# Hybrid recurrence and attention block with modulation and product-key expert layer

A Trainium2 kernel in raw Bass, and a series of changes to it. Each change is traced through the code, then its result is given.

The kernel keeps 256 tokens of 2048 channels as 16 tiles of 128 partitions and gives each engine one hand-ordered instruction stream. Weights and modulation tiles arrive by DMA through rings; the Tensor engine multiplies split high and low parts, while Scalar, Vector and Pool prepare those parts, and Scalar and Vector drain PSUM. For each normalisation, Vector's `mean_root` writes the mean square plus `EPS` into `ms`, Pool's `root` raises it to the power -0.5 into `rstd`, and Vector then scales the tokens. Six modulation vectors pass through `ps_modcol`; `s_modcol` counts them, and `s_modread` counts reads of them. Named semaphores carry every order between engines, and the `Steps` helper makes Vector and Scalar wait for their own earlier results.

## The inputs

The reference program's inputs, by name, type and shape:

~~~text
x: float32 [1, 256, 2048]
c: float32 [1, 2048]
w_mod: float32 [1, 2048, 12288]
b_mod: float32 [1, 12288]
norm_mix: float32 [1, 2048]
norm_ffn: float32 [1, 2048]
w_in: float32 [1, 2048, 5376]
conv_w: float32 [1, 4, 768]
conv_b: float32 [1, 768]
lru_w_rec: float32 [1, 6, 128, 128]
lru_b_rec: float32 [1, 768]
lru_w_in: float32 [1, 6, 128, 128]
lru_b_in: float32 [1, 768]
lru_lambda: float32 [1, 768]
rel_bias: float32 [32, 6]
gnorm_lru: float32 [1, 768]
gnorm_swa: float32 [1, 768]
gnorm_sb: float32 [1, 512]
w_out: float32 [1, 2048, 2048]
peer_wq: float32 [1, 2048, 2048]
peer_subkeys: float32 [1, 8, 2, 128, 128]
peer_u: float32 [1, 16384, 2048]
peer_v: float32 [1, 16384, 2048]
final_norm: float32 [2048]
~~~

## The kernel

This version passes the check below. Parts that the changes do not touch are left out, as marked.

~~~python
import math
from contextlib import ExitStack
import concourse.bass as bass
import numpy as np
from concourse import mybir
P = 128
F32 = mybir.dt.float32
F32R = mybir.dt.float32r
I32 = mybir.dt.int32
U32 = mybir.dt.uint32
ALU = mybir.AluOpType
ACT = mybir.ActivationFunctionType
AX = mybir.AxisListType
T = 256
TT = T // P
D = 2048
KD = D // P
EPS = 1e-6
LRU_N, SWA_H, SB_H = 6, 6, 4
CONV_W = 4
LRU_C = 8.0
HEAD_SCALE = 128.0 ** -0.5
PATTERNS = ((128, 1), (512, 4), (2048, 16))
BUCKETS, MAX_DIST = 32, 2048
NEG_INF = -1e30
TAKEN = -3.0e38
PEER_H, TOPK = 8, 16
HC = 2 * PEER_H
NB = 128
XA, QC, KC, VC, QB, KB, VB, GA, NZ = 0, 6, 10, 14, 18, 24, 30, 36, 42
N_OUT = NZ
N_WQ = N_OUT + KD
N_U = N_WQ + KD
W_RING = 4
# ... lines 35 to 38 left out
M_ALL = M_G2 + KD
M_RING = 2
M_RING0 = 4
GB = 2
FIRST = 12
EARLY = 20
LAG = 24
NV = NB // GB
assert LAG % (4 * GB) == 0
TAILS = LAG // GB // 4
V_TAIL = NV - 4 * TAILS + 2
GT = 4
TQ = 4
TW = T // TQ
SPREADS = T // GT
HOT_RING = 4
PAR = {}
# ... lines 56 to 61 left out
N_PAR = _at
CST = {"ident": (0, P), "iota": (P, P)}
N_CST = 2 * P
MIX = {"after": (0, P), "strict": (P, T), "bar": (P + T, T), "times": (P + 2 * T, T)}
N_MIX = P + 3 * T
N_SHIFT = T + P
class Steps:
    def __init__(self, engine, sem):
        self.engine, self.sem, self.n = engine, sem, 0
    def did(self, ins):
        ins.then_inc(self.sem, 1)
        self.n += 1
        return self.n
    def settle(self, n=None):
        self.engine.wait_ge(self.sem, self.n if n is None else n)
def hybrid_block(nc, xT, par, cst, mixc, shifts, relb, wmod, wst, lruw, subk, vtab, rel_dram, gates_dram, res_dram, out):
    ctx = ExitStack()
    with ctx:
        def sem(name):
            return ctx.enter_context(nc.semaphore(name))
        base = (nc.sbuf_base + 31) // 32 * 32
        size = (nc.sbuf_usable_end - base) // 4 - 8
        ctx.enter_context(nc.sbuf_tensor("slab", [P, size], F32))
        def at(name, kb, shape, dt=F32):
            assert kb * 256 + int(np.prod(shape)) <= size, name
            return nc.alloc_sbuf_tensor_at(name, [P, *shape], dt, offset=base + int(kb * 1024))
# ... lines 88 to 166 left out
        ps = ctx.enter_context(nc.psum_tensor("ps", [P, 8, 512], F32))
        def banks(b, *shape):
            n = int(np.prod(shape))
            flat = ps[:, b:b + (n + 511) // 512, :].rearrange("p a b -> p (a b)")[:, 0:n]
            names = "abcd"[:len(shape)]
            if len(shape) == 1:
                return flat
            return flat.rearrange(f"p ({' '.join(names)}) -> p {' '.join(names)}",
                                  **{names[i]: shape[i] for i in range(1, len(shape))})
        ps_w = [banks(0, T), banks(1, T)]
        ps_modcol = banks(7, 3, KD)
# ... lines 178 to 188 left out
        ps_y1 = [banks(6, 512), banks(7, 512)]
        def pcol(name, i=0, n=None):
            a, w = PAR[name]
            return par_sb[:, a + i:a + i + (w - i if n is None else n)]
        def mixcol(name, i=0):
            a, w = MIX[name]
            return mix_sb[:, a + i:a + w]
        ident, iota = cst_sb[:, 0:P], cst_sb[:, P:2 * P]
        csil = small[:, 0:KD]
        tiny = [small[:, 32 + 8 * i:32 + 8 * i + LRU_N] for i in range(8)]
        decay = small[:, 96:96 + LRU_N]
        ndecay = small[:, 104:104 + LRU_N]
        exponent = small[:, 144:145]
        stat = small[:, 112:112 + 4 * 8]
        def tile_of(tensor, i):
            return tensor[:, bass.ds(i, 1)].rearrange("p o t -> p (o t)")
        s_par, s_cst, s_x, s_rel, s_lruw, s_subk = (sem(n) for n in (
            "par_loaded", "cst_loaded", "x_loaded", "rel_loaded", "lru_weights_loaded", "subkeys_loaded"))
        s_w = [sem(f"w_loaded{i}") for i in range(W_RING)]
        s_m0 = [sem(f"first_mod_loaded{i}") for i in range(M_RING0)]
        s_m = [sem(f"mod_loaded{i}") for i in range(M_RING)]
        s_v = [sem(f"v_loaded{i}") for i in range(2 * GB)]
        s_g = [sem(f"gates_loaded{i}") for i in range(2)]
        s_spill, s_back = sem("x1_stored"), sem("x1_loaded")
        s_dve, s_act = sem("dve_steps"), sem("act_steps")
        s_ones, s_silu_e, s_lam = sem("ones_set"), sem("silu_exp"), sem("lambda_steps")
        s_sq, s_ssq, s_ms, s_root = sem("squared"), sem("square_sums"), sem("mean_squares"), sem("roots")
        s_xn, s_coef, s_h = sem("x_normed"), sem("coef_ready"), sem("h_lo_tiles")
        s_relw, s_relps, s_relrow, s_reld, s_relt = (sem("relbias_spread"), sem("relbias_in_psum"), sem("relbias_rows"),
                                                     sem("relbias_rows_stored"), sem("relbias_by_place"))
        s_exp = sem("exponent_set")
        s_h0 = sem("x_times_root")
        s_modlast = sem("last_shift1_quarters")
        s_modacc, s_modcol, s_modread = sem("mod_tiles_added"), sem("mod_columns"), sem("mod_columns_read")
        s_wmm, s_wev = sem("chunk_products"), sem("chunks_evacuated")
        s_conv, s_gate, s_sig, s_a = sem("conv_done"), sem("gates_in_psum"), sem("sigmoids"), sem("a_and_tanh")
        s_var, s_sqrt, s_gelu = sem("lru_scale_squared"), sem("lru_scale"), sem("gate_branch_done")
        s_vt, s_vev = sem("v_transposed"), sem("v_evacuated")
        s_sl, s_slr, s_sm, s_se, s_sp = (sem("swa_logits"), sem("swa_logits_read"), sem("swa_shifted"),
                                         sem("swa_exp"), sem("swa_probs"))
        s_spt, s_spe, s_so = sem("swa_probs_transposed"), sem("swa_probsT_ready"), sem("swa_out")
        s_bz, s_bzr, s_bln, s_bsp = sem("sb_scores"), sem("sb_scores_read"), sem("sb_log"), sem("sb_softplus")
        s_baf, s_bx, s_bex, s_bp, s_bo = (sem("sb_after"), sem("sb_exponent"), sem("sb_expd"), sem("sb_weights"),
# ... lines 232 to 247 left out
        def stretch(engine, n0, n1, body, per=4):
            if n1 - n0 >= 2 * per:
                assert (n1 - n0) % per == 0
                with engine.Fori(0, (n1 - n0) // per) as i:
                    for j in range(per):
                        body((n0 + j) % per, i * per + (n0 + j), i, n0 + j)
            else:
                for n in range(n0, n1):
                    body(n % per, n, 0, n)
        def turns(i, n, ring, per=4):
            return i * (per // ring) + (n // ring + 1)
        @block.sync
        def _(sp):
            sp.dma_start(par_sb[:], par).then_inc(s_par, 16)
            sp.dma_start(x0[:], xT).then_inc(s_x, 16)
            def load_mod0(slot, n):
                sp.dma_start(mod_ring0[:, slot], wmod[bass.ds(n, 1)].rearrange("o p n -> (o p) n")).then_inc(s_m0[slot], 16)
            def load_w(slot, n):
                sp.dma_start(wraw[:, slot], wst[bass.ds(n, 1)].rearrange("o p k c -> (o p) k c")).then_inc(s_w[slot], 16)
# ... lines 267 to 272 left out
            def next_mod0(j, n, i, k):
                sp.wait_ge(s_modacc, n - M_RING0 + 1)
                load_mod0(j, n)
            stretch(sp, M_RING0, M_G1, next_mod0)
            sp.dma_start(lw[:], lruw).then_inc(s_lruw, 16)
            sp.wait_ge(s_w[W_RING - 1], 16)
            def load_mod(j, n, i, k):
                if not (isinstance(n, int) and n < M_G1 + M_RING):
                    sp.wait_ge(s_modacc, n - M_RING + 1)
                sp.dma_start(mod_ring[:, k % 2], wmod[bass.ds(n, 1)].rearrange("o p n -> (o p) n")).then_inc(s_m[k % 2], 16)
            for n in range(M_G1, M_G1 + 4):
# ... lines 284 to 288 left out
            sp.dma_start(subk_sb[:], subk).then_inc(s_subk, 16)
            sp.wait_ge(s_wev, N_WQ)
            sp.dma_start(res_dram, res[:]).then_inc(s_spill, 16)
            stretch(sp, M_G2 + 8, M_ALL, load_mod)
            def load_v(j, n):
                sp.dma_start(vraw[:, j], vtab[bass.ds(n, 1)].rearrange("o p d -> (o p) d")).then_inc(s_v[j], 16)
            def load_g(half, n):
                sp.dma_start(gring[:, half].rearrange("p q b t -> p q (b t)"),
                             gates_dram[:, :, bass.ds(n * GB, GB), :].rearrange("q a b t -> a q (b t)")).then_inc(s_g[half], 16)
# ... lines 298 to 303 left out
            def next_group(half, n):
                sp.wait_ge(s_pm, n - 1)
                load_g(half, n)
                sp.wait_ge(s_vmm, n * 4 - 4)
                for j in range(GB):
                    load_v(half * GB + j, n * GB + j)
# ... lines 310 to 320 left out
            def load_tail(slot, n):
                sp.dma_start(wraw[:, slot].rearrange("p k c -> p (k c)"),
                             vtab[bass.ds(n, 1)].rearrange("o p d -> (o p) d")).then_inc(s_w[slot], 16)
# ... lines 324 to 348 left out
        def _(pe):
            mm = nc.tensor.matmul
            flip = nc.tensor.transpose
            def three(dst, hi, lo, src_hi, src_lo, first, last):
                mm(dst, hi, src_hi, start=first, stop=False)
                mm(dst, hi, src_lo, start=False, stop=False)
                return mm(dst, lo, src_hi, start=False, stop=last)
# ... lines 356 to 369 left out
            def sum_squares(dst, sq, tiles):
                for i, kk in enumerate(tiles):
                    r = mm(dst, ones[:], sq[:, kk, :], start=(i == 0), stop=(i == len(tiles) - 1))
                r.then_inc(s_ssq, 1)
# ... lines 374 to 379 left out
            r.then_inc(s_relps, 1)
            def mod_columns(col, acc, by_quarters=False):
                for kk in range(KD):
                    if by_quarters and kk % 4 == 0:
                        pe.wait_ge(*((s_modlast, kk // 4 + 1) if kk // 4 < 3 else (s_modacc, M_G1)))
                    r = mm(ps_modcol[:, col, kk:kk + 1], mod_acc[acc][:, kk * P:(kk + 1) * P], ones[:, 0:1],
                           start=True, stop=True)
                r.then_inc(s_modcol, 1)
            pe.wait_ge(s_ms, 1)
            pe.wait_ge(s_modacc, KD)
            mod_columns(0, 0)
            pe.wait_ge(s_coef, 1)
# ... lines 392 to 397 left out
            pe.wait_ge(s_conv, 1)
            pe.wait_ge(s_modread, 1)
            for g in range(2):
                for n in range(LRU_N):
# ... lines 402 to 404 left out
            def turn_values(first, rounds):
                for g, (z0, h0) in enumerate(rounds):
                    for i in range(4):
                        tt, h = first[g][i]
                        r = flip(ps_vt[g][:, i, :], z[:, z0 + h, tt * P:(tt + 1) * P], ident)
                    r.then_inc(s_vt, 1)
# ... lines 411 to 417 left out
            turn_values([[(0, h) for h in range(4)], [(1, h) for h in range(4)]], [(VC, SWA_H)] * 2)
            pe.wait_ge(s_modacc, M_S2)
            mod_columns(2, 0)
            stretch(pe, 18, 26, chunk)
            pe.wait_ge(s_bsp, 2)
# ... lines 423 to 437 left out
            pe.wait_ge(s_bx, 2)
            pe.wait_ge(s_modread, 2)
            for h in range(SWA_H):
                r = mm(ps_l1[:, h, :], z[:, QB + h, P:T], z[:, KB + h, :], start=True, stop=True)
# ... lines 442 to 466 left out
            r.then_inc(s_so, 1)
            pe.wait_ge(s_modacc, M_C2)
            mod_columns(0, 1)
            pe.wait_ge(s_sq, 2)
            sum_squares(ps_ssq[2], squares1, range(12, 16))
# ... lines 472 to 474 left out
            sum_squares(ps_ssq[1], squares1, range(6, 12))
            def x1_square(tile, n, first=False, last=False):
                pe.wait_ge(s_sqk, n)
                r = mm(ps_ssq[2], ones[:], sq_ring[:, tile % 4, :], start=first, stop=last, skip_group_check=True)
                return r
            def out_chunk(j, n, i, k):
                chunk(j, n, i, k, src=y_hi, tiles=(s_ylo, 0) if k == N_OUT else None)
                if k > N_OUT:
                    r = x1_square((k - N_OUT - 1) % 4, n - N_OUT, first=(k == N_OUT + 1 and isinstance(n, int)))
                    r.then_inc(s_ssq, 1)
            pe.wait_ge(s_modread, 3)
            for n in range(N_OUT, N_OUT + 4):
                out_chunk(n % 4, n, 0, n)
            stretch(pe, N_OUT + 4, N_OUT + 12, out_chunk)
            for n in range(N_OUT + 12, N_WQ):
                if n == N_OUT + 12:
                    pe.wait_ge(s_modacc, M_G2)
                    mod_columns(1, 0)
                out_chunk(n % 4, n, 0, n)
            x1_square(3, KD, last=True).then_inc(s_ssq, 1)
            pe.wait_ge(s_subk, 16)
            def scores(hc):
                pe.wait_ge(s_wev, N_WQ + hc + 1)
                if hc >= 4:
                    pe.wait_ge(s_scr, hc - 3)
                for tt in range(TT):
                    r = mm(ps_sc[hc % 4][:, tt, :], qry[:, hc % 4, tt * P:(tt + 1) * P], subk_sb[:, hc, :],
                           start=True, stop=True)
                r.then_inc(s_sc, 1)
            for hc in range(HC):
                chunk((N_WQ + hc) % 4, N_WQ + hc, 0, N_WQ + hc, src=h_hi, tiles=None if hc else (s_h, KD))
                if hc:
                    scores(hc - 1)
            def h2_chunk(j, n, i, k):
                chunk(j, n, i, k, src=h_hi)
            h2_chunk(N_U % 4, N_U, 0, N_U)
            scores(HC - 1)
            for n in range(N_U + 1, N_U + 4):
                h2_chunk(n % 4, n, 0, n)
            pe.wait_ge(s_modacc, M_ALL)
            mod_columns(2, 1)
            stretch(pe, N_U + 4, N_U + FIRST, h2_chunk)
            for tt in range(TT):
                pe.wait_ge(s_pk, tt + 1)
                for i in range(3):
                    r = flip(ps_spread[tt][:, i, :], pick_t[:, tt, i].rearrange("p h k -> p (h k)"), ident)
                r.then_inc(s_pkt, 1)
            pe.wait_ge(s_pkr, 2)
            def spread(r_, n, first=False):
                pe.wait_ge(s_hot, n + 1)
                if not first:
                    pe.wait_ge(s_gev, n - (HOT_RING - 1))
                for t in range(GT):
                    r = mm(ps_spread[r_][:, t, :], hot_a[:, r_, t, :], hot_b[:, r_, t, :], start=True, stop=True)
                r.then_inc(s_gmm, 1)
            per = SPREADS // (EARLY - FIRST)
            pe.wait_ge(s_modread, 5)
            def chunk_and_spreads(j, n, i, k):
                def between(kk):
                    if (kk + 1) % (KD // per) == 0:
                        m = (k - N_U - FIRST) * per + kk // (KD // per)
                        spread(m % HOT_RING, i * (4 * per) + m, first=(m < HOT_RING and isinstance(n, int)))
                chunk(j, n, i, k, src=h_hi, between=between)
            for n in range(N_U + FIRST, N_U + FIRST + 4):
                chunk_and_spreads(n % 4, n, 0, n)
            stretch(pe, N_U + FIRST + 4, N_U + EARLY, chunk_and_spreads)
            def u_block(j, n, i, k):
                pe.wait_ge(s_wlo, n - (N_U + EARLY - 1))
                pe.wait_ge(s_wev, n - 1)
                for kk in range(KD):
                    r = three(ps_w[k % 2], whi[:, j, kk, :], wlo[:, j, kk, :], h_hi[:, kk, :], h_lo[:, kk, :],
                              kk == 0, kk == KD - 1)
                r.then_inc(s_wmm, 1)
            for n in range(N_U + EARLY, N_U + LAG):
                u_block(n % 4, n, 0, n)
            v_ring = [(vhi[b], vlo[:, b]) for b in range(2 * GB)]
            w_ring = [tuple(w[:, (N_U + NB + b) % W_RING].rearrange("p k c -> p (k c)") for w in (whi, wlo))
                      for b in range(W_RING)]
            def v_group(half_, n, split, blocks, first=False, last=False):
                pe.wait_ge(s_plo, n + 1)
                for j in range(GB):
                    pe.wait_ge(split[0], split[1] + (j + 1))
                    wh, wl = phi[:, half_, j, 0:P], plo[:, half_, j, 0:P]
                    for u in range(4):
                        vh, vl = (v[:, u * 512:(u + 1) * 512] for v in blocks[j])
                        mm(ps_y0[u], wh, vh, start=(first and j == 0), stop=False, skip_group_check=True)
                        mm(ps_y0[u], wh, vl, start=False, stop=False, skip_group_check=True)
                        r = mm(ps_y0[u], wl, vh, start=False, stop=(last and j == GB - 1), skip_group_check=True)
                if last:
                    r.then_inc(s_y0mm, 1)
                for u in range(4):
# ... lines 566 to 574 left out
            def from_v(g, n, m, **kw):
                v_group(g, n, (s_vlo, m * GB), v_ring[g * GB:g * GB + GB], **kw)
            def from_w(g, n, m, **kw):
                v_group(g, n, (s_wlo, m - (N_U + EARLY)), w_ring[g * GB:g * GB + GB], **kw)
            loops = (NB - LAG) // (2 * GB)
            for g in range(2):
# ... lines 581 to 584 left out
            with pe.Fori(1, loops) as i:
                for g in range(2):
# ... lines 587 to 589 left out
                    from_v(g, i * 2 + g, i * 2 + g)
            def turn(i, last=False):
                for g in range(2):
                    from_v(g, i * 4 + (V_TAIL - 2 + g), i * 2 + (V_TAIL - 2 + g))
                for g in range(2):
                    from_w(g, i * 4 + (V_TAIL + g), i * (2 * GB) + (N_U + NB + g * GB), last=(last and g == 1))
            with pe.Fori(0, TAILS - 1) as i:
                turn(i)
            turn(TAILS - 1, last=True)
            pe.wait_ge(s_y0e, 4)
            pe.wait_ge(s_yadd, NV * 4)
# ... lines 601 to 608 left out
                r.then_inc(s_ssq, 1)
        @block.scalar
        def _(act):
            A = nc.scalar.activation
            own = Steps(act, s_act)
            act.wait_ge(s_par, 16)
            A(csil, pcol("c"), ACT.Exp, scale=-1.0).then_inc(s_silu_e, 1)
            own.did(A(tiny[0], pcol("lam"), ACT.Abs))
            own.settle()
            A(tiny[1], tiny[0], ACT.Exp, scale=-1.0).then_inc(s_lam, 1)
            act.wait_ge(s_x, 16)
            A(squares0[:], x0[:], ACT.Square).then_inc(s_sq, 1)
            act.wait_ge(s_relps, 1)
            A(rel_rows[:], ps[:, 0:SWA_H, 0:N_SHIFT], ACT.Copy).then_inc(s_relrow, 1)
            def load_w(slot, n):
                act.dma_start(wraw[:, slot], wst[bass.ds(n, 1)].rearrange("o p k c -> (o p) k c")).then_inc(s_w[slot], 16)
            def chunk_hi(i, k):
                act.wait_ge(s_w[k % 4], turns(i, k, W_RING) * 16)
                for half in range(2):
                    kk = slice(half * (KD // 2), (half + 1) * (KD // 2))
                    A(chi[:, k % 2, kk], wraw[:, k % 4, kk], ACT.Copy).then_inc(s_chi, 1)
            def multiplied(j, n, i, k):
                act.wait_ge(s_wmm, n + 1)
                load_w(j, n + 4)
                if k < N_U + EARLY - 2:
                    chunk_hi(i, k + 2)
            act.wait_ge(s_modacc, M_G1 - 3)
            for n in range(W_RING):
                load_w(n, n)
            act.wait_ge(s_h0, 1)
            chunk_hi(0, 0)
            def h_upper(dst, shift, base):
                for kk in range(KD):
                    act.wait_ge(s_xn, base + kk + 1)
                    A(dst[:, kk, :], hid[:, kk, :], ACT.Identity, bias=modv[:, shift, kk:kk + 1]).then_inc(s_hhi, 1)
            act.wait_ge(s_modread, 1)
            h_upper(h1_hi, 0, 0)
            chunk_hi(0, 1)
            def evac(j, n, i, k):
                multiplied(j, n, i, k)
                A(tile_of(z, n if k < GA else n - GA), ps_w[k % 2], ACT.Copy).then_inc(s_wev, 1)
# ... lines 650 to 707 left out
            act.wait_ge(s_spt, 2)
            A(pt0[:, :, P:T], ps_pt1[:, 0], ACT.Copy).then_inc(s_spe, 1)
            A(pt1[:], ps_pt1[:, 1], ACT.Copy).then_inc(s_spe, 1)
            stretch(act, 41, 42, evac)
            act.wait_ge(s_wev, NZ)
            A(z[:, 0:LRU_N], z[:, 0:LRU_N], ACT.Gelu_apprx_tanh).then_inc(s_gelu, 1)
            act.wait_ge(s_yc, 1)
            A(squares1[:, 12:16], yc[:], ACT.Square).then_inc(s_sq, 1)
            act.wait_ge(s_ya, 1)
            A(squares1[:, 0:6], hid[:, 0:6], ACT.Square).then_inc(s_sq, 1)
            act.wait_ge(s_yb, 1)
            A(squares1[:, 6:12], hid[:, 6:12], ACT.Square).then_inc(s_sq, 1)
            for kk in range(KD):
                act.wait_ge(s_y, kk + 1)
                A(y_hi[:, kk, :], hid[:, kk, :], ACT.Copy).then_inc(s_yhi, 1)
            def square_tile(j, n, i, k):
                multiplied(j, n, i, k)
                act.wait_ge(s_wev, n + 1)
                if not (isinstance(n, int) and n < N_OUT + 4):
                    act.wait_ge(s_ssq, n - (N_OUT + 4) + 1 + 4)
                A(sq_ring[:, (k - N_OUT) % 4, :], tile_of(res, n - N_OUT), ACT.Square).then_inc(s_sqk, 1)
            for n in range(N_OUT, N_OUT + 4):
                square_tile(n % 4, n, 0, n)
            stretch(act, N_OUT + 4, N_WQ, square_tile)
            h_upper(h_hi, 3, KD)
            def score_out(hc):
                act.wait_ge(s_sc, hc + 1)
                A(score[:, :, hc, :], ps_sc[hc % 4], ACT.Copy).then_inc(s_scr, 1)
            for hc in range(HC):
                multiplied((N_WQ + hc) % 4, N_WQ + hc, 0, N_WQ + hc)
                if hc >= 4:
                    act.wait_ge(s_sc, hc - 3)
                A(qry[:, hc % 4, :], ps_w[hc % 2], ACT.Copy).then_inc(s_wev, 1)
                if hc:
                    score_out(hc - 1)
            def gelu(n, k, b):
                act.wait_ge(s_wmm, n + 1)
                A(tile_of(act_u, b % LAG), ps_w[k % 2], ACT.Gelu_apprx_tanh).then_inc(s_wev, 1)
            def early_gelu(b):
                n = N_U + b
                multiplied(n % 4, n, 0, n)
                gelu(n, n, b)
# ... lines 750 to 758 left out
            for tt in range(TT):
                act.wait_ge(s_pkt, tt + 1)
                A(picks[:, :, tt * P:(tt + 1) * P], ps_spread[tt][:, 0:3], ACT.Copy).then_inc(s_pkr, 1)
            per = SPREADS // (EARLY - FIRST)
            for q in range(TQ):
                if q >= 2:
# ... lines 765 to 775 left out
            def w_hi(j, n, i, k):
                act.wait_ge(s_w[j], turns(i, k, W_RING) * 16)
                A(whi[:, j], wraw[:, j], ACT.Copy).then_inc(s_whi, 1)
            def v_hi(b, i, m):
                act.wait_ge(s_v[b], i * 16 + (m + 1) * 16)
                A(vhi[b], vraw[:, b], ACT.Copy).then_inc(s_vhi, 1)
            def p_hi(half_, n):
                act.wait_ge(s_pm, n + 1)
                A(phi[:, half_], praw[:, half_], ACT.Copy).then_inc(s_phi, 1)
            act.wait_ge(s_gst[2], 16)
            for n in range(N_U + EARLY, N_U + LAG):
                w_hi(n % 4, n, 0, n)
            for b in range(EARLY, LAG):
                gelu(N_U + b, b, b)
                if b < EARLY + GB:
                    n = N_U + b + 4
                    w_hi(n % 4, n, 0, n)
# ... lines 793 to 815 left out
            def v_next(g, i, n, m):
                for j in range(GB):
                    v_hi(g * GB + j, i, m)
                p_hi(g, n)
            def w_next(g, i):
                for j in range(GB):
                    k = N_U + NB + g * GB + j
                    w_hi(k % 4, 0, i, k)
                p_hi(g, i * 4 + (V_TAIL + g))
# ... lines 825 to 828 left out
                w_next(1, i)
                v_next(0, i, i * 4 + (V_TAIL + 2), turn + 1)
            v_next(1, 0, NV - 3, turn + TAILS - 1)
            w_next(0, TAILS - 1)
            w_next(1, TAILS - 1)
            act.wait_ge(s_y0mm, 1)
            for u in range(4):
                A(y0[:, u * 512:(u + 1) * 512], ps_y0[u], ACT.Copy).then_inc(s_y0e, 1)
            act.wait_ge(s_vmm, NV * 4)
            for kk in range(KD):
                act.wait_ge(s_x2, kk + 1)
                A(squares3[:, kk, :], res2[:, kk, :], ACT.Square).then_inc(s_sqk, 1)
        @block.vector
        def _(dve):
            V = nc.vector
            own = Steps(dve, s_dve)
            def mean_root(srcs, sums, n):
                dve.wait_ge(s_ssq, sums)
                m = len(srcs)
                for i, (src, width) in enumerate(srcs):
                    r = V.tensor_scalar(ms[:, i, :], src, 1.0 / width, EPS, ALU.mult, ALU.add)
                    if i < m - 1:
                        own.did(r)
                own.settle()
                r.then_inc(s_ms, 1)
                dve.wait_ge(s_root, n)
            V.memset(ones[:], 1.0).then_inc(s_ones, 1)
            dve.wait_ge(s_silu_e, 1)
            own.did(V.tensor_scalar(csil, csil, 1.0, None, ALU.add)); own.settle()
            own.did(V.reciprocal(csil, csil)); own.settle()
            own.did(V.tensor_tensor(csil, csil, pcol("c"), ALU.mult)); own.settle()
            def add_mod(q, kk, tile, loaded, done, first):
                dve.wait_ge(*loaded)
                col = csil[:, kk:kk + 1] if isinstance(kk, int) else csil[:, bass.ds(kk, 1)]
                if first:
                    V.tensor_scalar(mod_acc[q][:], tile, col, None, ALU.mult).then_inc(s_modacc, 1)
                else:
                    dve.wait_ge(s_modacc, done)
                    V.scalar_tensor_tensor(mod_acc[q][:], tile, col, mod_acc[q][:], ALU.mult,
                                           ALU.add).then_inc(s_modacc, 1)
            def mod0(j, n, i, k):
                add_mod(k // KD, i * 4 + k % KD, mod_ring0[:, j], (s_m0[j], turns(i, k, M_RING0) * 16), n, k % KD == 0)
            def mod_one(j, n, i, k):
                part, kk = (k - M_G1) // KD, (k - M_G1) % KD
                add_mod(part % 2, i * 4 + kk, mod_ring[:, k % 2], (s_m[k % 2], i * 32 + ((k - M_G1) // 2 + 1) * 16), n,
                        kk == 0)
            for n in range(4):
                mod0(n, n, 0, n)
            mean_root([(banks(7, T), D)], 1, 1)
            V.tensor_tensor(hid[:], x0[:], rstd[:, 0:1, :].to_broadcast([P, KD, T]), ALU.mult).then_inc(s_h0, 1)
            dve.wait_ge(s_rel, 32)
            V.tensor_copy(relw[0:BUCKETS], relb_sb[0:BUCKETS].unsqueeze(2).to_broadcast([BUCKETS, SWA_H, P])).then_inc(s_relw, 1)
            stretch(dve, 4, KD, mod0)
            for n in range(KD, KD + 4):
# ... lines 883 to 895 left out
            dve.wait_ge(s_m0[n % 4], turns(0, n, M_RING0) * 16)
            dve.wait_ge(s_modacc, n)
            for u in range(4):
                sl = slice(u * 512, (u + 1) * 512)
                r = V.scalar_tensor_tensor(mod_acc[1][:, sl], mod_ring0[:, n % 4, sl], csil[:, KD - 1:KD],
                                           mod_acc[1][:, sl], ALU.mult, ALU.add)
                r.then_inc(s_modlast if u < 3 else s_modacc, 1)
            dve.wait_ge(s_modcol, 2)
            V.tensor_tensor(modv[:, 0, :], ps_modcol[:, 1, :], pcol("b_mod", 0, KD), ALU.add).then_inc(s_modread, 1)
            def h_lower(hi, shift, base):
                for kk in range(KD):
                    dve.wait_ge(s_hhi, base + kk + 1)
                    V.scalar_tensor_tensor(h_lo[:, kk, :], hid[:, kk, :], modv[:, shift, kk:kk + 1],
                                           hi[:, kk, :].bitcast(F32), ALU.add, ALU.subtract).then_inc(s_h, 1)
            dve.wait_ge(s_modread, 1)
            h_lower(h1_hi, 0, 0)
            dve.wait_ge(s_relt, 16)
            dve.wait_ge(s_cst, 32)
            own.did(V.tensor_tensor(relbias[:], relbias[:], mixcol("bar").unsqueeze(1).to_broadcast([P, SWA_H, T]),
                                    ALU.add))
            dve.wait_ge(s_lam, 1)
            e, s_, s2, acc = tiny[1], tiny[2], tiny[3], tiny[4]
            own.did(V.tensor_scalar(s_, e, 2.0, None, ALU.add)); own.settle()
            own.did(V.reciprocal(s_, s_)); own.settle()
            own.did(V.tensor_tensor(s_, s_, e, ALU.mult)); own.settle()
            own.did(V.tensor_tensor(s2, s_, s_, ALU.mult)); own.settle()
# ... lines 922 to 963 left out
            def strict(w):
                return mixcol("strict")[:, 0:w].unsqueeze(1).to_broadcast([P, SB_H, w])
# ... lines 966 to 970 left out
            dve.wait_ge(s_modcol, 3)
            V.tensor_tensor(modv[:, 2, :], ps_modcol[:, 2, :], pcol("b_mod", 2 * KD, KD), ALU.add).then_inc(s_modread, 1)
            stretch(dve, M_S2 + 4, M_S2 + 12, mod_one)
            dve.wait_ge(s_baf, 1)
# ... lines 975 to 982 left out
            def swa_shift(i, l, src, width):
                dve.wait_ge(s_sl, i + 1)
                V.scalar_tensor_tensor(l[:], src, HEAD_SCALE, relbias[:, :, T - width:T], ALU.mult,
                                       ALU.add).then_inc(s_slr, 1)
                dve.wait_ge(s_slr, i + 1)
                top = stat[:, 8 * i:8 * i + SWA_H]
                own.did(V.tensor_reduce(top, l[:], AX.X, ALU.max)); own.settle()
                V.tensor_tensor(l[:], l[:], top.unsqueeze(2).to_broadcast([P, SWA_H, width]),
                                ALU.subtract).then_inc(s_sm, 1)
            def swa_probs(i, l, width):
                dve.wait_ge(s_se, i + 1)
                times = mixcol("times", T - width).unsqueeze(1).to_broadcast([P, SWA_H, width])
                own.did(V.tensor_tensor(l[:], l[:], times, ALU.mult)); own.settle()
                tot = stat[:, 16 + 8 * i:16 + 8 * i + SWA_H]
                own.did(V.tensor_reduce(tot, l[:], AX.X, ALU.add)); own.settle()
                own.did(V.reciprocal(tot, tot)); own.settle()
                V.tensor_tensor(l[:], l[:], tot.unsqueeze(2).to_broadcast([P, SWA_H, width]), ALU.mult).then_inc(s_sp, 1)
            swa_shift(0, l1, ps_l1, T)
            swa_shift(1, l0, ps_l0, P)
# ... lines 1002 to 1010 left out
            dve.wait_ge(s_modcol, 4)
            V.tensor_tensor(modv[:, 3, :], ps_modcol[:, 0, :], pcol("b_mod", 3 * KD, KD), ALU.add).then_inc(s_modread, 1)
            mean_root([(ps_ssq[0], 768), (ps_ssq[1], 768), (ps_ssq[2], 512)], 4, 2)
            def y_lower(kk):
                dve.wait_ge(s_yhi, kk + 1)
                V.tensor_tensor(h_lo[:, kk, :], hid[:, kk, :], y_hi[:, kk, :].bitcast(F32), ALU.subtract).then_inc(s_ylo, 1)
# ... lines 1017 to 1025 left out
            def x1_tile(j, n, i, k):
                dve.wait_ge(s_wmm, n + 1)
                if k == N_OUT:
                    dve.wait_ge(s_x, 32)
                x_ = tile_of(res, n - N_OUT)
                V.scalar_tensor_tensor(x_, ps_w[k % 2], modv[:, 2, bass.ds(n - N_OUT, 1)], x_, ALU.mult,
                                       ALU.add).then_inc(s_wev, 1)
                m = k - N_OUT + M_C2 + 8
                mod_one(m % 4, n + (M_C2 + 8 - N_OUT), i, m)
            for n in range(N_OUT, N_WQ):
                x1_tile(n % 4, n, 0, n)
            dve.wait_ge(s_modcol, 5)
            V.tensor_tensor(modv[:, 4, :], ps_modcol[:, 1, :], pcol("b_mod", 4 * KD, KD), ALU.add).then_inc(s_modread, 1)
            dve.wait_ge(s_modread, 4)
            V.scalar_tensor_tensor(coef[:, 1, :], modv[:, 4, :], 1.0, pcol("norm_ffn"), ALU.add,
                                   ALU.mult).then_inc(s_coef, 1)
# ... lines 1042 to 1072 left out
            for tt in range(TT):
# ... lines 1074 to 1084 left out
                if tt == 0:
                    dve.wait_ge(s_modcol, 6)
                    V.tensor_tensor(modv[:, 5, :], ps_modcol[:, 2, :], pcol("b_mod", 5 * KD, KD),
                                    ALU.add).then_inc(s_modread, 1)
                for c in range(2):
                    if c == 0:
# ... lines 1091 to 1101 left out
                own.did(V.reciprocal(tot, tot)); own.settle()
                V.tensor_tensor(gate, gate, tot.unsqueeze(2).to_broadcast(tri), ALU.mult).then_inc(s_pk, 1)
            dve.wait_ge(s_pkr, 2)
            def one_hots(r_, n, first=False):
                if not first:
                    dve.wait_ge(s_gmm, n - (HOT_RING - 1))
                V.tensor_tensor(hot_a[:, r_], iota.unsqueeze(1).to_broadcast([P, GT, P]),
                                picks[:, 0, bass.ds(n * GT, GT)].unsqueeze(2).to_broadcast([P, GT, P]), ALU.is_equal)
                for t in range(GT):
                    b, g = (picks[:, i, bass.ds(n * GT + t, 1)] for i in (1, 2))
                    r = V.tensor_scalar(hot_b[:, r_, t, :], iota, b, g, ALU.is_equal, ALU.mult)
                r.then_inc(s_hot, 1)
# ... lines 1114 to 1118 left out
            def w_lo(j, n):
                dve.wait_ge(s_whi, n - (N_U + EARLY - 1))
                V.tensor_tensor(wlo[:, j], wraw[:, j], whi[:, j].bitcast(F32), ALU.subtract).then_inc(s_wlo, 1)
            def v_lo(b, n):
                dve.wait_ge(s_vhi, n + 1)
                V.tensor_tensor(vlo[:, b], vraw[:, b], vhi[b].bitcast(F32), ALU.subtract).then_inc(s_vlo, 1)
            def p_mul(half_, n, first=False):
                dve.wait_ge(s_g[half_], (n - half_) * 8 + 16)
                for j in range(GB):
                    b = n * GB + j
                    r = V.tensor_tensor(praw[:, half_, j].rearrange("p (q t) -> p q t", q=TQ),
                                        tile_of(act_u, b % LAG).rearrange("p (q t) -> p q t", q=TQ),
                                        gring[:, half_, :, j, :], ALU.mult)
                r.then_inc(s_pm, 1)
            def p_lo(half_, n):
                dve.wait_ge(s_phi, n + 1)
                V.tensor_tensor(plo[:, half_], praw[:, half_], phi[:, half_].bitcast(F32),
                                ALU.subtract).then_inc(s_plo, 1)
            for n in range(N_U + EARLY, N_U + LAG):
                w_lo(n % 4, n)
            own.did(V.memset(yacc[:], 0.0)); own.settle()
# ... lines 1140 to 1146 left out
            def add_y(n):
                for u in range(4):
                    dve.wait_ge(s_vmm, n * 4 + (u + 1))
                    y_ = yacc[:, u * 512:(u + 1) * 512]
                    if not isinstance(n, int) or n:
                        dve.wait_ge(s_yadd, n * 4 + (u - 3))
                    V.tensor_tensor(y_, y_, ps_y1[u % 2], ALU.add).then_inc(s_yadd, 1)
# ... lines 1154 to 1174 left out
            def v_next(g, n, m):
                p_mul(g, n)
                for j in range(GB):
                    v_lo(g * GB + j, m * GB + j)
                p_lo(g, n)
                add_y(n - 1)
            def w_next(g, n, m):
                p_mul(g, n)
                for j in range(GB):
                    w_lo((N_U + NB + g * GB + j) % 4, m + j)
                p_lo(g, n)
                add_y(n - 1)
# ... lines 1187 to 1198 left out
                V.scalar_tensor_tensor(res2[:, kk, :], banks(kk % 4, T), modv[:, 5, kk:kk + 1], res2[:, kk, :], ALU.mult,
                                       ALU.add).then_inc(s_x2, 1)
            mean_root([(banks(7, T), D)], 4 + 2 * KD, 4)
            for kk in range(KD):
                V.scalar_tensor_tensor(res2[:, kk, :], res2[:, kk, :], pcol("final_norm", kk, 1), rstd[:, 0, :],
                                       ALU.mult, ALU.mult).then_inc(s_o, 1)
        @block.gpsimd
        def _(pool):
            def load_mod(j, n, i, k):
                if not (isinstance(n, int) and n < M_G1 + M_RING):
                    pool.wait_ge(s_modacc, n - M_RING + 1)
                pool.dma_start(mod_ring[:, k % 2], wmod[bass.ds(n, 1)].rearrange("o p n -> (o p) n")).then_inc(s_m[k % 2], 16)
            def root(n, m):
                pool.wait_ge(s_ms, n)
                nc.gpsimd.tensor_tensor(rstd[:, 0:m, :], ms[:, 0:m, :], exponent.unsqueeze(1).to_broadcast([P, m, T]),
                                        ALU.pow).then_inc(s_root, 1)
            nc.gpsimd.memset(exponent, -0.5).then_inc(s_exp, 1)
            pool.wait_ge(s_exp, 1)
            root(1, 1)
            pool.wait_ge(s_relrow, 1)
            pool.dma_start(rel_dram.rearrange("h (p e) -> p h e", p=P), rel_rows[:]).then_inc(s_reld, 16)
            pool.wait_ge(s_reld, 16)
            pool.dma_start(relbias[:], rel_dram[:, P - 1:P - 1 + P * (N_SHIFT - 1)].rearrange(
                "h (p e) -> p h e", p=P)[:, :, 0:T]).then_inc(s_relt, 16)
            def chunk_lo(j, n, i, k):
                for half in range(2):
                    kk = slice(half * (KD // 2), (half + 1) * (KD // 2))
                    pool.wait_ge(s_chi, n * 2 + (half + 1))
                    nc.gpsimd.tensor_tensor(wlo[:, j, kk], wraw[:, j, kk], chi[:, k % 2, kk].bitcast(F32),
                                            ALU.subtract).then_inc(s_clo, 1)
            stretch(pool, 0, N_OUT + 2, chunk_lo)
            root(2, 3)
            stretch(pool, N_OUT + 2, N_WQ + 2, chunk_lo)
            root(3, 1)
            last = (N_U + EARLY) // 4 * 4
            stretch(pool, N_WQ + 2, last, chunk_lo)
            stretch(pool, last, N_U + EARLY, chunk_lo)
            pool.wait_ge(s_spill, 16)
            pool.wait_ge(s_vmm, (NV - 2) * 4)
            pool.dma_start(res2[:], res_dram).then_inc(s_back, 16)
            root(4, 1)
            for q in range(4):
                pool.wait_ge(s_o, 4 * q + 4)
                pool.dma_start(out[:, 4 * q:4 * q + 4], res2[:, 4 * q:4 * q + 4]).then_inc(s_st, 16)
            pool.wait_ge(s_st, 64)
def t5_bucket(dist):
    exact = BUCKETS // 2
    large = exact + (np.log(np.maximum(dist, 1) / exact) / np.log(MAX_DIST / exact) * (BUCKETS - exact)).astype(np.int32)
    return np.where(dist < exact, dist, np.minimum(large, BUCKETS - 1))
def constants():
    p = np.arange(P)[:, None]
    cst = np.zeros((P, N_CST + N_MIX), np.float32)
    def put(name, value):
        a, w = CST[name] if name in CST else (N_CST + MIX[name][0], MIX[name][1])
        cst[:, a:a + w] = value
# ... lines 1254 to 1264 left out
def kernel(x, c, w_mod, b_mod, norm_mix, norm_ffn, w_in, conv_w, conv_b, lru_w_rec, lru_b_rec, lru_w_in, lru_b_in,
# ... lines 1266 to 1269 left out
    A = np.asarray
    def cols(v):
        return A(v).reshape(-1, P).T
# ... lines 1273 to 1276 left out
    def chunks(w):
        return A(w).reshape(KD, P, -1, P).transpose(2, 1, 0, 3)
# ... lines 1279 to 1298 left out
    aps = {k: nc.dram_tensor(k, v.shape, mybir.dt.from_np(v.dtype), kind="ExternalInput").ap() for k, v in arrays.items()}
    gates = nc.dram_tensor("gates_dram", (TQ, P, NB, TW), F32, kind="Internal").ap()
    rel = nc.dram_tensor("rel_dram", (SWA_H, P * N_SHIFT), F32, kind="Internal").ap()
    kept = nc.dram_tensor("x1_dram", (P, KD, T), F32, kind="Internal").ap()
    out = nc.dram_tensor("out", (P, KD, T), F32, kind="ExternalOutput").ap()
# ... lines 1304 to 1308 left out
~~~

## The check

Each version is built for the chip and then run in the instruction-level simulator with its race detector on. The run must end, and the outputs must be finite and agree with the reference within bounds. A version can fail by a data race (a PSUM bank conflict among them), a semaphore race, a deadlock, NaN or inf, wrong values, a read of memory that it has not written, or a refusal by the build. The simulator fills memory that was never written with NaN and refuses most reads of bytes that still belong to an earlier tile.

## Change 1, to the kernel above

~~~diff
--- before.py
+++ after.py
@@ -198,7 +198,6 @@
         tiny = [small[:, 32 + 8 * i:32 + 8 * i + LRU_N] for i in range(8)]
         decay = small[:, 96:96 + LRU_N]
         ndecay = small[:, 104:104 + LRU_N]
-        exponent = small[:, 144:145]
         stat = small[:, 112:112 + 4 * 8]
         def tile_of(tensor, i):
             return tensor[:, bass.ds(i, 1)].rearrange("p o t -> p (o t)")
@@ -216,7 +215,6 @@
         s_xn, s_coef, s_h = sem("x_normed"), sem("coef_ready"), sem("h_lo_tiles")
         s_relw, s_relps, s_relrow, s_reld, s_relt = (sem("relbias_spread"), sem("relbias_in_psum"), sem("relbias_rows"),
                                                      sem("relbias_rows_stored"), sem("relbias_by_place"))
-        s_exp = sem("exponent_set")
         s_h0 = sem("x_times_root")
         s_modlast = sem("last_shift1_quarters")
         s_modacc, s_modcol, s_modread = sem("mod_tiles_added"), sem("mod_columns"), sem("mod_columns_read")
@@ -618,6 +616,10 @@
             A(tiny[1], tiny[0], ACT.Exp, scale=-1.0).then_inc(s_lam, 1)
             act.wait_ge(s_x, 16)
             A(squares0[:], x0[:], ACT.Square).then_inc(s_sq, 1)
+            def root(n, m):
+                act.wait_ge(s_ms, n)
+                A(ms[:, 0:m, :], ms[:, 0:m, :], ACT.Sqrt).then_inc(s_root, 1)
+            root(1, 1)
             act.wait_ge(s_relps, 1)
             A(rel_rows[:], ps[:, 0:SWA_H, 0:N_SHIFT], ACT.Copy).then_inc(s_relrow, 1)
             def load_w(slot, n):
@@ -717,6 +719,7 @@
             A(squares1[:, 0:6], hid[:, 0:6], ACT.Square).then_inc(s_sq, 1)
             act.wait_ge(s_yb, 1)
             A(squares1[:, 6:12], hid[:, 6:12], ACT.Square).then_inc(s_sq, 1)
+            root(2, 3)
             for kk in range(KD):
                 act.wait_ge(s_y, kk + 1)
                 A(y_hi[:, kk, :], hid[:, kk, :], ACT.Copy).then_inc(s_yhi, 1)
@@ -729,6 +732,7 @@
             for n in range(N_OUT, N_OUT + 4):
                 square_tile(n % 4, n, 0, n)
             stretch(act, N_OUT + 4, N_WQ, square_tile)
+            root(3, 1)
             h_upper(h_hi, 3, KD)
             def score_out(hc):
                 act.wait_ge(s_sc, hc + 1)
@@ -838,6 +842,7 @@
             for kk in range(KD):
                 act.wait_ge(s_x2, kk + 1)
                 A(squares3[:, kk, :], res2[:, kk, :], ACT.Square).then_inc(s_sqk, 1)
+            root(4, 1)
         @block.vector
         def _(dve):
             V = nc.vector
@@ -852,6 +857,8 @@
                 own.settle()
                 r.then_inc(s_ms, 1)
                 dve.wait_ge(s_root, n)
+                own.did(V.reciprocal(rstd[:, 0:len(srcs), :], ms[:, 0:len(srcs), :]))
+                own.settle()
             V.memset(ones[:], 1.0).then_inc(s_ones, 1)
             dve.wait_ge(s_silu_e, 1)
             own.did(V.tensor_scalar(csil, csil, 1.0, None, ALU.add)); own.settle()
@@ -1208,13 +1215,6 @@
                 if not (isinstance(n, int) and n < M_G1 + M_RING):
                     pool.wait_ge(s_modacc, n - M_RING + 1)
                 pool.dma_start(mod_ring[:, k % 2], wmod[bass.ds(n, 1)].rearrange("o p n -> (o p) n")).then_inc(s_m[k % 2], 16)
-            def root(n, m):
-                pool.wait_ge(s_ms, n)
-                nc.gpsimd.tensor_tensor(rstd[:, 0:m, :], ms[:, 0:m, :], exponent.unsqueeze(1).to_broadcast([P, m, T]),
-                                        ALU.pow).then_inc(s_root, 1)
-            nc.gpsimd.memset(exponent, -0.5).then_inc(s_exp, 1)
-            pool.wait_ge(s_exp, 1)
-            root(1, 1)
             pool.wait_ge(s_relrow, 1)
             pool.dma_start(rel_dram.rearrange("h (p e) -> p h e", p=P), rel_rows[:]).then_inc(s_reld, 16)
             pool.wait_ge(s_reld, 16)
@@ -1226,17 +1226,11 @@
                     pool.wait_ge(s_chi, n * 2 + (half + 1))
                     nc.gpsimd.tensor_tensor(wlo[:, j, kk], wraw[:, j, kk], chi[:, k % 2, kk].bitcast(F32),
                                             ALU.subtract).then_inc(s_clo, 1)
-            stretch(pool, 0, N_OUT + 2, chunk_lo)
-            root(2, 3)
-            stretch(pool, N_OUT + 2, N_WQ + 2, chunk_lo)
-            root(3, 1)
-            last = (N_U + EARLY) // 4 * 4
-            stretch(pool, N_WQ + 2, last, chunk_lo)
-            stretch(pool, last, N_U + EARLY, chunk_lo)
+            stretch(pool, 0, (N_U + EARLY) // 4 * 4, chunk_lo)
+            stretch(pool, (N_U + EARLY) // 4 * 4, N_U + EARLY, chunk_lo)
             pool.wait_ge(s_spill, 16)
             pool.wait_ge(s_vmm, (NV - 2) * 4)
             pool.dma_start(res2[:], res_dram).then_inc(s_back, 16)
-            root(4, 1)
             for q in range(4):
                 pool.wait_ge(s_o, 4 * q + 4)
                 pool.dma_start(out[:, 4 * q:4 * q + 4], res2[:, 4 * q:4 * q + 4]).then_inc(s_st, 16)
~~~

The change replaces the Pool `pow` with an in-place `Sqrt` of `ms` on the Scalar engine and a Vector `reciprocal` into `rstd`, and removes `exponent` and `s_exp`. Two things are to be checked: whether each `root` call sits in the Scalar stream where `s_ms` can arrive without a cycle of waits, and whether `chunk_lo` still covers every chunk once with correct `s_chi` counts.

Ahead of `root(1, 1)` Scalar issues the `squares0` Square that feeds `mean_root([(banks(7, T), D)], 1, 1)`; its `s_relps` wait comes behind. Ahead of `root(2, 3)` stand three `squares1` Squares, for the three sums that take `s_ssq` from 1 to 4; the `s_y` waits come behind. Ahead of `root(3, 1)` stand 16 `square_tile` steps, matching 15 + 1 `x1_square` sums, and their `chunk_hi` has reached chunk 59 while out chunks end at 57. `root(4, 1)` follows the 16 `squares3` Squares. Each `s_ms` can therefore arrive, and Vector's reciprocal, after `s_root`, puts the inverse root into `rstd` and settles before any reader.

`N_U + EARLY` is 94, and `94 // 4 * 4` is 92. The first `stretch` makes 23 trips of four; the second, two long, is unrolled as 92 and 93. Slots stay `n % 4` and `chi` halves `n % 2`. The waits on `s_chi` end at 93 * 2 + 2 = 188. Scalar splits chunks 0 and 1, then `k + 2` for `k < 92`: 94 chunks, 188 increments. Every chunk is covered once.

Verdict: it passes the check.

Result: the version passed the check.

## Change 2, on top of change 1

~~~diff
--- before.py
+++ after.py
@@ -849,16 +849,13 @@
             own = Steps(dve, s_dve)
             def mean_root(srcs, sums, n):
                 dve.wait_ge(s_ssq, sums)
-                m = len(srcs)
                 for i, (src, width) in enumerate(srcs):
                     r = V.tensor_scalar(ms[:, i, :], src, 1.0 / width, EPS, ALU.mult, ALU.add)
-                    if i < m - 1:
+                    if i < len(srcs) - 1:
                         own.did(r)
                 own.settle()
                 r.then_inc(s_ms, 1)
                 dve.wait_ge(s_root, n)
-                own.did(V.reciprocal(rstd[:, 0:len(srcs), :], ms[:, 0:len(srcs), :]))
-                own.settle()
             V.memset(ones[:], 1.0).then_inc(s_ones, 1)
             dve.wait_ge(s_silu_e, 1)
             own.did(V.tensor_scalar(csil, csil, 1.0, None, ALU.add)); own.settle()
~~~

The change removes the Vector `reciprocal` and its settle from the end of `mean_root` and writes `len(srcs)` in place of `m`. Two things are to be checked: whether the `s_root` wait alone still orders the Scalar `Sqrt` before what follows `mean_root`, and whether `rstd` is written with the inverse root of the mean square before its readers use it.

Scalar's `root` waits on `s_ms`, and `A(ms[:, 0:m, :], ms[:, 0:m, :], ACT.Sqrt).then_inc(s_root, 1)` signals on completion. `dve.wait_ge(s_root, n)` is now the last line of `mean_root`, so Vector goes on only with the `Sqrt` finished. `len(srcs)` equals the former `m`, so the same steps are marked by `own.did`. This order holds.

The `Sqrt` has `ms` as both input and output. The deleted `V.reciprocal` was the step that carried an inverse into `rstd`. Directly after `mean_root([(banks(7, T), D)], 1, 1)` Vector multiplies `x0` by `rstd[:, 0:1, :].to_broadcast([P, KD, T])`. Up to there Vector has written `ones`, `csil`, `mod_acc[0]` and `ms`; Scalar has written `csil`, two `tiny` slices, `squares0` and `ms`; Pool stands at its opening wait on `s_relrow`.

So the 256 columns of `rstd` that this multiply reads have received no data. The simulator keeps NaN in such memory and the check fails on the read. A chip would scale every token by leftover bytes, so the fault is real there too.

Verdict: it reads memory that it has not written, or goes out of bounds.

Result: the version read memory that it had not written, or went out of bounds.

~~~text
RuntimeError: Attempt to read data for sbuf tensor rstd_56 (id: 14) accessed memory that's uninitialized
~~~

## Change 3, on top of change 1

This one passes the check and is taken as given; later changes start from it.

~~~diff
--- before.py
+++ after.py
@@ -215,6 +215,7 @@
         s_xn, s_coef, s_h = sem("x_normed"), sem("coef_ready"), sem("h_lo_tiles")
         s_relw, s_relps, s_relrow, s_reld, s_relt = (sem("relbias_spread"), sem("relbias_in_psum"), sem("relbias_rows"),
                                                      sem("relbias_rows_stored"), sem("relbias_by_place"))
+        s_exp = sem("exponent_set")
         s_h0 = sem("x_times_root")
         s_modlast = sem("last_shift1_quarters")
         s_modacc, s_modcol, s_modread = sem("mod_tiles_added"), sem("mod_columns"), sem("mod_columns_read")
@@ -849,10 +850,9 @@
             own = Steps(dve, s_dve)
             def mean_root(srcs, sums, n):
                 dve.wait_ge(s_ssq, sums)
-                m = len(srcs)
                 for i, (src, width) in enumerate(srcs):
                     r = V.tensor_scalar(ms[:, i, :], src, 1.0 / width, EPS, ALU.mult, ALU.add)
-                    if i < m - 1:
+                    if i < len(srcs) - 1:
                         own.did(r)
                 own.settle()
                 r.then_inc(s_ms, 1)
~~~

## Change 4, on top of change 3

~~~diff
--- before.py
+++ after.py
@@ -215,7 +215,6 @@
         s_xn, s_coef, s_h = sem("x_normed"), sem("coef_ready"), sem("h_lo_tiles")
         s_relw, s_relps, s_relrow, s_reld, s_relt = (sem("relbias_spread"), sem("relbias_in_psum"), sem("relbias_rows"),
                                                      sem("relbias_rows_stored"), sem("relbias_by_place"))
-        s_exp = sem("exponent_set")
         s_h0 = sem("x_times_root")
         s_modlast = sem("last_shift1_quarters")
         s_modacc, s_modcol, s_modread = sem("mod_tiles_added"), sem("mod_columns"), sem("mod_columns_read")
@@ -510,8 +509,6 @@
             scores(HC - 1)
             for n in range(N_U + 1, N_U + 4):
                 h2_chunk(n % 4, n, 0, n)
-            pe.wait_ge(s_modacc, M_ALL)
-            mod_columns(2, 1)
             stretch(pe, N_U + 4, N_U + FIRST, h2_chunk)
             for tt in range(TT):
                 pe.wait_ge(s_pk, tt + 1)
@@ -527,7 +524,6 @@
                     r = mm(ps_spread[r_][:, t, :], hot_a[:, r_, t, :], hot_b[:, r_, t, :], start=True, stop=True)
                 r.then_inc(s_gmm, 1)
             per = SPREADS // (EARLY - FIRST)
-            pe.wait_ge(s_modread, 5)
             def chunk_and_spreads(j, n, i, k):
                 def between(kk):
                     if (kk + 1) % (KD // per) == 0:
~~~

The change removes `s_exp`, the Tensor engine's `mod_columns(2, 1)` with its wait for `M_ALL`, and its wait for `s_modread` to reach 5. Two things are to be checked: whether the `spread` products stay ordered against the read of `ps_modcol` without that `s_modread` wait, and whether `s_modcol` reaches every count that the Vector engine awaits before writing `modv`.

`spread` begins with `pe.wait_ge(s_hot, n + 1)`, and Vector's `one_hots` raises `s_hot` only after the whole `tt` loop, which holds the `modv[:, 5, :]` read of `ps_modcol`. The Trainium skill's PSUM page calls the Vector queue strict FIFO, so that read stands ahead of every spread product even without the `s_modread` wait. This place does not decide.

Each `mod_columns` call raises `s_modcol` by 1. Vector awaits 2, 3, 4, 5 and 6 for columns 1, 2, 0, 1 and 2. With the call in the lines left out, the one that Vector awaits at 2, the fifth is `mod_columns(1, 0)`; the next call was the removed `mod_columns(2, 1)`, so the count stops at 5.

In the `tt == 0` body Vector parks on `dve.wait_ge(s_modcol, 6)`. The `V.tensor_tensor(gate, gate, ...)` that raises `s_pk` lies behind it in the same body, so `s_pk` stays 0. The Tensor engine runs its `h2_chunk` stretch, then parks on `pe.wait_ge(s_pk, tt + 1)`, which asks for 1. Vector waits for a sixth count that no instruction raises any more, and the Tensor engine waits for Vector: a deadlock, and the engines fed by them stop too.

Verdict: it deadlocks.

Result: the version deadlocked.

~~~text
DeadlockException: Deadlock detected!
simulate(): machine quiescent with 32 timeline(s) still parked — deadlock:
  core 0 I-10642: parked on SemWait { wait: SyncWait { sync_type: semaphore, id: 196, ant_name: Some("chunk_hi_halves"), wait_mode: sem_ge_reg, wait_value: None, wait_reg: Some("Pool_tmp_10639") }, receive_overhead_ns: 35 }
  core 0 I-10644: parked on DeviceAcquire { device: Engine { engine: Pool, component: WAIT_STAGE }, role: OTHER, parts: DeviceParts { mask: 65535, mode: 0 } }
  core 0 I-336: parked on SemWait { wait: SyncWait { sync_type: semaphore, id: 189, ant_name: Some("gates_stored0"), wait_mode: sem_ge_imm, wait_value: Some(16), wait_reg: None }, receive_overhead_ns: 0 }
[cut]
~~~
